# A change to a kernel

A Trainium2 kernel in Tile. Each change is traced through the code before it is run; then its result is given, and at the end why.

## The inputs

From the reference program:

~~~python
D_MODEL = 2048
BATCH = 1
SEQ = 256
DEPTH = 1
SB_HEADS = 8
SB_HEAD_DIM = 128
SB_WIDTH = SB_HEADS * SB_HEAD_DIM
SB_BLOCK = 128
SSD_D_INNER = 2048
SSD_HEAD_DIM = 64
SSD_HEADS = SSD_D_INNER // SSD_HEAD_DIM
SSD_GROUPS = 8
SSD_HEADS_PER_GROUP = SSD_HEADS // SSD_GROUPS
SSD_STATE = 128
SSD_CONV = 4
SSD_CHUNK = 256
SSD_CONV_CH = SSD_D_INNER + 2 * SSD_GROUPS * SSD_STATE
MEM_LEN = 256
MEM_HEADS = 4
MEM_HEAD_DIM = 256
MEM_WIDTH = MEM_HEADS * MEM_HEAD_DIM
N_BRANCHES = 3
NORM_EPS = 1e-6
IN_SPLITS = (SB_WIDTH, SB_WIDTH, SB_WIDTH, SB_WIDTH,
             SSD_D_INNER, SSD_CONV_CH, SSD_HEADS,
             MEM_WIDTH, MEM_WIDTH,
             N_BRANCHES * D_MODEL)
IN_WIDTH = sum(IN_SPLITS)
kernel_name = 'hybrid_stickbreak_ssd_memory_gated'
_drawn_inputs = setup_inputs
def setup_inputs(seed: int = 0) -> dict:
    key = jax.random.key(seed)
    ks = jax.random.split(key, 20)
    def dense(k, fan_in, fan_out):
        return jax.random.normal(k, (DEPTH, fan_in, fan_out), jnp.float32) * fan_in ** -0.5
    def gain(k, dim):
        return 1.0 + 0.02 * jax.random.normal(k, (DEPTH, dim), jnp.float32)
    dt0 = jnp.exp(jax.random.uniform(ks[8], (DEPTH, SSD_HEADS), jnp.float32,
                                     float(np.log(1e-3)), float(np.log(1e-1))))
    dt_bias = dt0 + jnp.log(-jnp.expm1(-dt0))
    a_log = jnp.log(jax.random.uniform(ks[9], (DEPTH, SSD_HEADS), jnp.float32, 1.0, 16.0))
    return {
        'x': jax.random.normal(ks[0], (BATCH, SEQ, D_MODEL), jnp.float32),
        'mem': jax.random.normal(ks[1], (BATCH, MEM_LEN, D_MODEL), jnp.float32),
        'norm_w': gain(ks[2], D_MODEL),
        'mem_norm_w': gain(ks[3], D_MODEL),
        'w_in': dense(ks[4], D_MODEL, IN_WIDTH),
        'b_gate': 0.01 * jax.random.normal(ks[5], (DEPTH, N_BRANCHES * D_MODEL), jnp.float32),
        'conv_w': jax.random.normal(ks[6], (DEPTH, SSD_CONV, SSD_CONV_CH), jnp.float32) * SSD_CONV ** -0.5,
        'conv_b': 0.01 * jax.random.normal(ks[7], (DEPTH, SSD_CONV_CH), jnp.float32),
        'dt_bias': dt_bias,
        'a_log': a_log,
        'd_skip': 1.0 + 0.1 * jax.random.normal(ks[10], (DEPTH, SSD_HEADS), jnp.float32),
        'ssd_norm_w': gain(ks[11], SSD_D_INNER),
        'w_mem_kv': dense(ks[12], D_MODEL, 2 * MEM_WIDTH),
        'w_branch_sb': dense(ks[13], SB_WIDTH, D_MODEL),
        'w_branch_ssd': dense(ks[14], SSD_D_INNER, D_MODEL),
        'w_branch_mem': dense(ks[15], MEM_WIDTH, D_MODEL),
        'w_out': dense(ks[16], D_MODEL, D_MODEL),
        'final_norm_w': 1.0 + 0.02 * jax.random.normal(ks[17], (D_MODEL,), jnp.float32),
    }
def setup_inputs(seed=0):
    import zlib
    import numpy as np
    out = dict(_drawn_inputs(seed))
    spreads = {}
    factors = {'norm_w': 3.555,
     'mem_norm_w': 8.0,
     'b_gate': 26.698,
     'conv_b': 58.076,
     'ssd_norm_w': 48.512,
     'final_norm_w': 8.01,
     'd_skip': 8.0}
    for name, (base, spread) in spreads.items():
        noise = np.random.default_rng([zlib.crc32(name.encode()), seed]).standard_normal(out[name].shape)
        drawn = base * np.exp(spread * noise) if base else spread * noise
        out[name] = __import__('jax').numpy.asarray(drawn.astype(out[name].dtype))
    for name, factor in factors.items():
        out[name] = (out[name] * factor).astype(out[name].dtype)
    return out
~~~

## The kernel

This version passes the check below. Parts that the changes do not touch are left out, as marked.

~~~python
# ... lines 1 to 4 stand in the diff
import concourse.tile as tile
from concourse import mybir
from concourse.masks import make_identity
from concourse._compat import with_exitstack
F32 = mybir.dt.float32
F32R = mybir.dt.float32r
AF = mybir.ActivationFunctionType
ALU = mybir.AluOpType
AX = mybir.AxisListType
P = 128
D = 2048
T = 256
NKT = D // P
GW = 512
# ... lines 19 to 24 stand in the diff
MEM_HEADS = 4
SSD_GROUPS = 8
SSD_HEADS = 32
C_SBQ, C_SBK, C_SBV, C_SBZ = 0, 1024, 2048, 3072
C_SSDZ, C_XBC, C_DT = 4096, 6144, 10240
C_MEMQ, C_MEMZ, C_GATE = 10272, 11296, 12320
# ... lines 31 to 37 left out
):
    nc = tc.nc
    const = ctx.enter_context(tc.tile_pool(name="const", bufs=1))
    big = ctx.enter_context(tc.tile_pool(name="big", bufs=16))
    stage = ctx.enter_context(tc.tile_pool(name="stage", bufs=3))
    tmp = ctx.enter_context(tc.tile_pool(name="tmp", bufs=2))
    sm = ctx.enter_context(tc.tile_pool(name="sm", bufs=4))
    dram = ctx.enter_context(tc.tile_pool(name="dram", bufs=1, space=bass.MemoryType.DRAM))
    psA = ctx.enter_context(tc.tile_pool(name="psA", bufs=4, space=bass.MemoryType.PSUM))
    psB = ctx.enter_context(tc.tile_pool(name="psB", bufs=4, space=bass.MemoryType.PSUM))
    cnt = [0]
    def nm(s):
        cnt[0] += 1
        return f"{s}_{cnt[0]}"
# ... lines 52 to 60 stand in the diff
        return tmp.tile(shape, F32, tag="tq", name=nm(n), bufs=2)
    def small(shape, n="small"):
# ... lines 63 to 71 stand in the diff
    convw = const.tile([P, 4, 32], F32, name="convw")
    normw, ssdw, convb = vecs[:, 0:16], vecs[:, 16:32], vecs[:, 32:64]
    vrows_m = tb([16, P], "vrows_m")
    nc.scalar.dma_start(vrows_m, mem_norm_w.rearrange("(r c) -> r c", c=P))
    ones = const.tile([P, P], F32, name="ones")
    nc.gpsimd.memset(ones, 1.0)
    ident = const.tile([P, P], F32, name="ident")
    make_identity(nc, ident)
    mhalf = const.tile([P, 2], F32, name="mhalf")
    nc.gpsimd.memset(mhalf, -0.5)
# ... lines 82 to 92 stand in the diff
    lower = const.tile([P, P], F32, name="lower")
    nc.gpsimd.affine_select(out=lower, in_=ones, compare_op=ALU.is_ge, fill=0.0,
                            base=0, pattern=[[1, P]], channel_multiplier=-1)
    smask = const.tile([P, 3, P], F32, name="smask")
    nc.gpsimd.memset(smask, 0.0)
    for i in (0, 2):
        nc.gpsimd.affine_select(out=smask[:, i], in_=smask[:, 1], compare_op=ALU.is_gt,
                                fill=NEG, base=0, pattern=[[1, P]], channel_multiplier=-1)
    dmask = const.tile([P, P], F32, name="dmask")
# ... lines 102 to 104 left out
    dtb, arow, drow = hrow[:, 0], hrow[:, 1], hrow[:, 2]
    rs_mem = const.tile([P, 2], F32, name="rs_mem")
    rs_x = const.tile([P, 2], F32, name="rs_x")
    rbc_m = const.tile([P, T], F32, name="rbc_m")
    rbc_x = const.tile([P, T], F32, name="rbc_x")
    dts = const.tile([P, 2, SSD_HEADS], F32, name="dts")
    nac = const.tile([P, 2, SSD_HEADS], F32, name="nac")
    edge = const.tile([P, 2, SSD_HEADS], F32, name="edge")
    def rsqrt_mean(dst, ss, n, k):
        m = small([P, k], "ms")
        nc.gpsimd.tensor_scalar(m, ss, 1.0 / n, EPS, ALU.mult, ALU.add)
        nc.gpsimd.tensor_tensor(dst, m, mhalf[:, 0:k], ALU.pow)
# ... lines 117 to 127 stand in the diff
            self.lo = [slot([P, 8, T], F32R, n + "l") for _ in range(nk // 8)]
# ... lines 129 to 136 stand in the diff
                next(lane[0])
                return
# ... lines 139 to 158 stand in the diff
            raw = load_chunk(w, c0, GW, k0, kc)
            if before is not None:
                before(k0)
            wh = stage.tile([P, kc, GW], F32R, tag="wh", name=nm("wh"))
            wl = stage.tile([P, kc, GW], F32R, tag="wl", name=nm("wl"))
            split(wh, wl, raw)
            for j in range(kc):
                kt = k0 + j
                lh, ll = lhs.at(kt)
                first, last = kt == 0, kt == nk - 1
                if cols:
                    for b in range(4):
                        a = acc[b // 2][:, (b % 2) * T:(b % 2 + 1) * T]
                        bs = slice(b * P, (b + 1) * P)
                        nc.tensor.matmul(a, wh[:, j, bs], lh, start=first and b % 2 == 0,
                                         stop=False, skip_group_check=True)
                        nc.tensor.matmul(a, wh[:, j, bs], ll, start=False, stop=False,
                                         skip_group_check=True)
                        nc.tensor.matmul(a, wl[:, j, bs], lh, start=False, stop=last,
                                         skip_group_check=True)
                    continue
                for t in range(2):
                    a = acc[t]
                    tt = slice(t * P, (t + 1) * P)
                    nc.tensor.matmul(a, lh[:, tt], wh[:, j], start=first, stop=False)
# ... lines 184 to 194 stand in the diff
                nc.vector.tensor_tensor(dst[:, b0 + 2 * pr:b0 + 2 * pr + 2], acc[pr],
                                        scale.unsqueeze(1).to_broadcast([P, 2, T]), ALU.mult)
# ... lines 197 to 207 stand in the diff
                u = tq([P, 2, T], "u")
                nc.vector.tensor_tensor(u, acc[pr], scale.unsqueeze(1).to_broadcast([P, 2, T]),
                                        ALU.mult)
                bs = slice(b0 + 2 * pr, b0 + 2 * pr + 2)
                split(dst.hi[0][:, bs], dst.lo[0][:, bs], u)
        return evac
    def to_split_rows(hi, lo, c0, scales):
        def evac(acc):
            for t in range(2):
                split(hi[:, t, c0:c0 + GW], lo[:, t, c0:c0 + GW], acc[t],
                      scale=scales[:, t:t + 1])
        return evac
    def to_rows(dst, c0, scales):
        def evac(acc):
            for t in range(2):
                nc.scalar.activation(dst[:, t, c0:c0 + GW], acc[t], AF.Copy,
                                     scale=scales[:, t:t + 1])
        return evac
    def load_rows(src, n):
        rows = [slot([P, D], F32, n) for _ in range(2)]
        def part(c0, c1):
            for t in range(2):
                nc.sync.dma_start(rows[t][:, c0:c1], src[t * P:(t + 1) * P, c0:c1])
        return rows, part
    def rows_to_cols(rows, dst, w, k0):
        ps = bank([P, 2, T], "xt")
        for j in range(2):
# ... lines 235 to 251 stand in the diff
    mrows, mload = load_rows(mem, "mrows")
    xrows, xload = load_rows(x, "xrows")
    ss_m = const.tile([P, 2, 4], F32, name="ss_m")
    ss_x = const.tile([P, 2, 4], F32, name="ss_x")
# ... lines 256 to 377 stand in the diff
        for kt in range(NKT):
            for i, part in enumerate(hT.at(kt)):
                nc.tensor.matmul(acc, wd2[:, kt].rearrange("p a b -> p (a b)"), part,
                                 start=(kt + i == 0), stop=(kt == NKT - 1 and i == 1))
            if kt % 4 == 3:
                yield
        dT = tq([64, T], "dT")
        nc.vector.tensor_tensor(dT, acc, rbc_x[0:64], ALU.mult)
        yield
        acc = bank([P, 2, SSD_HEADS], "dtr")
        for t in range(2):
            nc.tensor.matmul(acc[:, t], dT[:, t * P:(t + 1) * P], fold, start=True, stop=True)
        yield
        w = t4([P, 8, 2, SSD_HEADS], "dtw")
        xv, ab, den, r, z, po, adt = (w[:, i] for i in range(7))
        nc.vector.tensor_tensor(xv, acc, dtb.unsqueeze(1).to_broadcast([P, 2, SSD_HEADS]),
# ... lines 394 to 402 stand in the diff
        nc.vector.tensor_tensor(r, r, ab, ALU.mult)
        nc.vector.tensor_tensor(z, r, r, ALU.mult)
        nc.vector.tensor_scalar(po, z, 2.0 / 19.0, 2.0 / 17.0, ALU.mult, ALU.add)
        for k in range(15, 0, -2):
            nc.vector.tensor_tensor(po, po, z, ALU.mult)
            nc.vector.tensor_scalar(po, po, 2.0 / k, None, ALU.add)
            if k % 4 == 3:
                yield
        nc.vector.tensor_tensor(po, po, r, ALU.mult)
        nc.vector.scalar_tensor_tensor(dts.rearrange("p a b -> p (a b)"),
                                       xv.rearrange("p a b -> p (a b)"), 0.0,
                                       po.rearrange("p a b -> p (a b)"), ALU.max, ALU.add)
        nc.vector.tensor_tensor(adt, dts, av.unsqueeze(1).to_broadcast([P, 2, SSD_HEADS]),
                                ALU.mult)
        yield
        ps = bank([P, 3, SSD_HEADS], "acps")
# ... lines 419 to 440 stand in the diff
    for g in range(2):
        gemm(hT, NKT, w_in, C_SBQ + g * GW, to_cols(qS, 4 * g, rbc_x), cols=True)
    for g in range(2):
        gemm(hT, NKT, w_in, C_SBK + g * GW, to_cols(kS, 4 * g, rbc_x), cols=True)
# ... lines 445 to 451 stand in the diff
        nc.tensor.matmul(lg[:, 0:256], kS[:, h, 0:P], qS[:, h], start=True, stop=True)
        nc.tensor.matmul(lg[:, 256:384], kS[:, h, P:T], qS[:, h, P:T], start=True, stop=True)
        yield
# ... lines 455 to 465 stand in the diff
        cu = bank([P, 3 * P], "scu")
        nc.tensor.matmul(cu[:, 0:128], upper, sp[:, 0:128], start=True, stop=True)
        nc.tensor.matmul(cu[:, 128:256], upper, sp[:, 128:256], start=True, stop=False)
        nc.tensor.matmul(cu[:, 128:256], ones, sp[:, 256:384], start=False, stop=True)
# ... lines 470 to 477 stand in the diff
                         skip_group_check=True)
        nc.tensor.matmul(po[:, P:T], vS[:, 1, hs], lm[:, 256:384], start=False, stop=True,
                         skip_group_check=True)
        yield
        o = tq([P, T], "so")
# ... lines 483 to 490 stand in the diff
            for t in range(2):
                nc.scalar.activation(zD[t][:, c0:c0 + GW], acc[t], AF.Copy,
                                     scale=rs_x[:, t:t + 1])
        return evac
    for g in range(4):
        gemm(hT, NKT, w_in, C_SSDZ + g * GW, z_evac(g * GW))
# ... lines 497 to 532 stand in the diff
        xp = bank([P, 2, T], "xp")
        for b in range(2):
            i = 2 * g + b
# ... lines 536 to 543 stand in the diff
        xs = tb([P, 2, T], "xs")
        xe = tq([P, 3, P], "xe")
# ... lines 546 to 594 stand in the diff
        for b in range(2):
# ... lines 596 to 609 stand in the diff
        ps = bank([P, 2, T], "mt")
        for j in range(2):
# ... lines 612 to 626 stand in the diff
        def evac(acc):
            for t in range(2):
                if br == 0:
                    nc.vector.tensor_tensor(merged[t][:, cs], acc[t], sig[:, t], ALU.mult)
                else:
                    nc.vector.tensor_tensor(sig[:, t], acc[t], sig[:, t], ALU.mult)
# ... lines 633 to 646 stand in the diff
            sig = t4([P, 2, GW], "sig")
            gemm(hT, NKT, w_in, C_GATE + g0 + g * GW, gate_evac(g0 + g * GW, sig))
            gemm(src, nk, wb, g * GW, branch_evac(br, g, sig))
    yo = [slot([P, D], F32, "yo") for _ in range(2)]
    fw = slot([P, D], F32, "fw")
    nc.scalar.dma_start(fw, final_norm_w.partition_broadcast(P))
    ssy = const.tile([P, 2, 5], F32, name="ssy")
    msy = const.tile([P, 2], F32, name="msy")
    def out_half(t, g, acc, xr):
        cs = slice(g * GW, (g + 1) * GW)
        nc.vector.tensor_tensor(yo[t][:, cs], acc, xr, ALU.add)
        junk = tq([P, GW], "junk")
        nc.scalar.activation(junk, yo[t][:, cs], AF.Square, accum_out=ssy[:, t, g:g + 1])
        nc.gpsimd.tensor_tensor(yo[t][:, cs], yo[t][:, cs], fw[:, cs], ALU.mult)
        if g == 2:
            s1 = small([P, 1], "fs")
            nc.vector.tensor_reduce(s1, ssy[:, t, 0:3], AX.X, ALU.add)
            nc.vector.tensor_scalar(msy[:, t:t + 1], s1, 1.0 / D, EPS, ALU.mult, ALU.add)
    def last_half(t, acc, xr):
        for i in range(2):
            cs = slice(3 * GW + i * T, 3 * GW + (i + 1) * T)
            ps = slice(i * T, (i + 1) * T)
            nc.vector.tensor_tensor(yo[t][:, cs], acc[:, ps], xr[:, ps], ALU.add)
            junk = tq([P, T], "junk")
            nc.scalar.activation(junk, yo[t][:, cs], AF.Square,
                                 accum_out=ssy[:, t, 3 + i:4 + i])
            nc.gpsimd.tensor_scalar(msy[:, t:t + 1], ssy[:, t, 3 + i:4 + i], 1.0 / D,
                                    msy[:, t:t + 1], ALU.mult, ALU.add)
        rs = small([P, 1], "frs")
        nc.gpsimd.tensor_tensor(rs, msy[:, t:t + 1], mhalf[:, 0:1], ALU.pow)
        cs = slice(3 * GW, D)
        nc.vector.tensor_tensor(yo[t][:, cs], yo[t][:, cs], fw[:, cs], ALU.mult)
        for c0, c1, eng, dma in ((0, 512, nc.vector, nc.sync), (512, 896, nc.scalar, nc.scalar),
                                 (896, 1408, nc.vector, nc.sync),
                                 (1408, 1664, nc.scalar, nc.scalar),
                                 (1664, 2048, nc.vector, nc.sync)):
# ... lines 683 to 693 left out
    def out_evac(g):
        xr = x_chunk(g)
        def evac(acc):
            for t in range(2):
                out_half(t, g, acc[t], xr[:, t])
        return evac
    for g in range(3):
        gemm(mT[0], NKT, w_out, g * GW, out_evac(g))
    g = 3
    xr = x_chunk(g)
    his, los = [], []
    for k0 in range(0, NKT, KC):
        if k0 % 4 == 0:
            his.append(slot([P, 4, GW], F32R, "wlh"))
# ... lines 708 to 713 stand in the diff
        for kt in range(NKT):
            lh, ll = mT[0].at(kt)
            wh, wl = his[kt // 4][:, kt % 4], los[kt // 4][:, kt % 4]
            nc.tensor.matmul(acc, lh[:, tt], wh, start=(kt == 0), stop=False)
            nc.tensor.matmul(acc, lh[:, tt], wl, start=False, stop=False)
            nc.tensor.matmul(acc, ll[:, tt], wh, start=False, stop=(kt == NKT - 1))
# ... lines 720 to 724 left out
def kernel(**inputs):
# ... lines 726 to 730 left out
    for name in _INS:
# ... lines 732 to 735 left out
        args.append(nc.dram_tensor(f"in_{name}_dram", a.shape, mybir.dt.from_np(a.dtype),
# ... lines 737 to 742 left out
~~~

## The check

Each version is built for the chip and then run in the instruction-level simulator with its race detector on. The run must end, and the outputs must be finite and agree with the reference within bounds. A version can fail by a data race, a semaphore race, a deadlock, NaN or inf, wrong values, a read of memory that it has not written, or a refusal by the build. The simulator fills memory that was never written with NaN and refuses most reads of bytes that still belong to an earlier tile. Tile gives a tile its slot at its first write; tiles of one tag take their slots in the order in which the code first writes them, while other ready work may be reordered; a deadlock over slots is found when the kernel is built.

## Change 1, to the kernel above

~~~diff
--- before.py
+++ after.py
@@ -1,4 +1,4 @@
-import math
+import heapq
 from collections import deque
 from contextlib import ExitStack
 import concourse.bass as bass
@@ -19,6 +19,8 @@
 KC = 2
 EPS = 1e-6
 RAWB = 4
+LATE = 3
+STAT = []
 WARM = 8
 NEG = -1.0e30
 SB_HEADS = 8
@@ -52,9 +54,9 @@
     def slot(shape, dt=F32, n="slot"):
         return big.tile(shape, dt, tag="slot", name=nm(n))
     def t4(shape, n="t4"):
-        return tmp.tile(shape, F32, tag="t4", name=nm(n), bufs=3)
+        return tmp.tile(shape, F32, tag="t4", name=nm(n), bufs=2)
     def ta(shape, n):
-        return tmp.tile(shape, F32, tag="ta", name=nm(n), bufs=3)
+        return tmp.tile(shape, F32, tag="ta", name=nm(n), bufs=4)
     def tb(shape, n, dt=F32):
         return tmp.tile(shape, dt, tag="tb", name=nm(n), bufs=4)
     def tq(shape, n):
@@ -63,9 +65,7 @@
         return sm.tile(shape, F32, tag="small", name=nm(n), bufs=12)
     def bank(shape, n="bank"):
         return psB.tile(shape, F32, tag="bank", name=nm(n))
-    pinned = [True]
-    def pin(ins):
-        return tc.keep_in_program_order(ins) if pinned[0] else ins
+    ctx.enter_context(tc.manual_schedule())
     nc.scalar.preload_act_table_set("silu_and_others")
     memw = const.tile([P, 16], F32, name="memw")
     vecs = const.tile([P, 64], F32, name="vecs")
@@ -82,11 +82,13 @@
     fold = const.tile([64, 32], F32, name="fold")
     nc.gpsimd.tensor_tensor(fold, ident[0:64, 0:32], ident[0:64, 32:64], ALU.add)
     warm = bank([P, P], "warm")
-    for _ in range(WARM):
-        nc.tensor.matmul(warm, ones, ones, start=True, stop=True)
+    def keep_warm(n):
+        for _ in range(n):
+            nc.tensor.matmul(warm, ones, ones, start=True, stop=True)
+    keep_warm(WARM)
     vp = bank([P, 16], "vp")
-    pin(nc.tensor.transpose(vp, vrows_m, ident[0:16, 0:16]))
-    pin(nc.vector.tensor_copy(memw, vp))
+    nc.tensor.transpose(vp, vrows_m, ident[0:16, 0:16])
+    nc.vector.tensor_copy(memw, vp)
     upper = const.tile([P, P], F32, name="upper")
     nc.gpsimd.affine_select(out=upper, in_=ones, compare_op=ALU.is_gt, fill=0.0,
                             base=0, pattern=[[-1, P]], channel_multiplier=1)
@@ -117,11 +119,11 @@
     def split(hi, lo, src, scale=None):
         h32 = hi.bitcast(F32)
         if scale is None:
-            pin(nc.scalar.activation(hi, src, AF.Copy))
-            pin(nc.vector.tensor_tensor(lo, src, h32, ALU.subtract))
+            nc.scalar.activation(hi, src, AF.Copy)
+            nc.vector.tensor_tensor(lo, src, h32, ALU.subtract)
         else:
-            pin(nc.scalar.activation(hi, src, AF.Copy, scale=scale))
-            pin(nc.vector.scalar_tensor_tensor(lo, src, scale, h32, ALU.mult, ALU.subtract))
+            nc.scalar.activation(hi, src, AF.Copy, scale=scale)
+            nc.vector.scalar_tensor_tensor(lo, src, scale, h32, ALU.mult, ALU.subtract)
     class Cols:
         def __init__(self, nk, n):
             self.hi = [slot([P, 8, T], F32R, n + "h") for _ in range(nk // 8)]
@@ -129,8 +131,11 @@
         def at(self, kt):
             return self.hi[kt // 8][:, kt % 8], self.lo[kt // 8][:, kt % 8]
     lanes = [deque(), deque()]
-    post = deque()
-    turn = [0]
+    late = []
+    now = [0]
+    def defer(fn, chunks=LATE):
+        cnt[0] += 1
+        heapq.heappush(late, (now[0] + chunks, cnt[0], fn))
     def advance(lane):
         while lane:
             try:
@@ -139,20 +144,27 @@
             except StopIteration:
                 lane.popleft()
     def pump():
-        turn[0] += 1
-        if post:
-            post.popleft()()
-        advance(lanes[turn[0] % 2])
+        now[0] += 1
+        while late and late[0][0] <= now[0]:
+            heapq.heappop(late)[2]()
+        advance(lanes[now[0] % 2])
+    def finish():
+        while lanes[0] or lanes[1]:
+            STAT.append(now[0])
+            for lane in lanes:
+                advance(lane)
     def drain():
-        while lanes[0] or lanes[1] or post:
+        while lanes[0] or lanes[1] or late:
+            STAT.append(now[0])
             pump()
+    def silu(a, chunks=LATE):
+        defer(lambda: nc.scalar.activation(a, a, AF.Silu), chunks)
     def load_chunk(w, c0, width, k0, kc):
         raw = stage.tile([P, kc, width], F32, tag="raw", name=nm("raw"), bufs=RAWB)
         nc.sync.dma_start(
             raw, w[k0 * P:(k0 + kc) * P, c0:c0 + width].rearrange("(k p) n -> p k n", p=P))
         return raw
-    def gemm(lhs, nk, w, c0, evac, cols=False, before=None, pumps=True,
-             sizes=None):
+    def gemm(lhs, nk, w, c0, evac, cols=False, before=None, sizes=None):
         acc = [psA.tile([P, GW], F32, tag="acc", name=nm("acc")) for _ in range(2)]
         k0 = 0
         for kc in sizes or [KC] * (nk // KC):
@@ -184,11 +196,10 @@
                     nc.tensor.matmul(a, lh[:, tt], wl[:, j], start=False, stop=False)
                     nc.tensor.matmul(a, ll[:, tt], wh[:, j], start=False, stop=last)
             k0 += kc
-            if pumps:
-                pump()
+            pump()
         if cols:
             acc = [a.rearrange("p (b t) -> p b t", t=T) for a in acc]
-        evac(acc)
+        defer(lambda: evac(acc))
     def to_cols(dst, b0, scale):
         def evac(acc):
             for pr in range(2):
@@ -197,11 +208,15 @@
         return evac
     def spread(dst, rs):
         dg = tq([P, 2, P], "dg")
+        for t in range(2):
+            nc.vector.tensor_scalar(dg[:, t], ident, rs[:, t:t + 1], None, ALU.mult)
+        yield
         ps = bank([P, T], "rbc")
         for t in range(2):
-            nc.vector.tensor_scalar(dg[:, t], ident, rs[:, t:t + 1], None, ALU.mult)
             nc.tensor.matmul(ps[:, t * P:(t + 1) * P], ones, dg[:, t], start=True, stop=True)
+        yield
         nc.vector.tensor_copy(dst, ps)
+        yield
     def to_split_cols(dst, b0, scale):
         def evac(acc):
             for pr in range(2):
@@ -235,17 +250,19 @@
             for t in range(2):
                 nc.tensor.transpose(ps[:, j, t * P:(t + 1) * P],
                                     rows[t][:, (k0 + j) * P:(k0 + j + 1) * P], ident)
-        for j in range(2):
-            hi, lo = dst.at(k0 + j)
-            split(hi, lo, ps[:, j], scale=w[:, k0 + j:k0 + j + 1])
+        def rest():
+            for j in range(2):
+                hi, lo = dst.at(k0 + j)
+                split(hi, lo, ps[:, j], scale=w[:, k0 + j:k0 + j + 1])
+        return rest
     def row_squares(rows, ss, q):
         for t in range(2):
             junk = tq([P, 512], "junk")
-            pin(nc.scalar.activation(junk, rows[t][:, q * 512:(q + 1) * 512], AF.Square,
-                                     accum_out=ss[:, t, q:q + 1]))
+            nc.scalar.activation(junk, rows[t][:, q * 512:(q + 1) * 512], AF.Square,
+                                     accum_out=ss[:, t, q:q + 1])
     def row_scales(dst, ss):
         s1 = small([P, 2], "s1")
-        pin(nc.vector.tensor_reduce(s1, ss, AX.X, ALU.add))
+        nc.vector.tensor_reduce(s1, ss, AX.X, ALU.add)
         rsqrt_mean(dst, s1, D, 2)
     memT = Cols(NKT, "memT")
     hT = Cols(NKT, "hT")
@@ -256,122 +273,72 @@
     kT = Cols(8, "kT")
     vh = slot([P, 2, 1024], F32R, "vh")
     vl = slot([P, 2, 1024], F32R, "vl")
-    def before0(k0):
-        if k0 % 2:
-            return
-        if k0 == 0:
-            mload(2 * P, 4 * P)
-            mload(4 * P, 8 * P)
-        elif k0 in (2, 4):
-            mload((k0 + 2) * 2 * P, (k0 + 4) * 2 * P)
-        rows_to_cols(mrows, memT, memw, k0)
-    def mem_scales(acc):
-        row_scales(rs_mem, ss_m)
-        to_split_rows(vh, vl, 0, rs_mem)(acc)
-        spread(rbc_m, rs_mem)
-    def x_steps():
-        ps = bank([P, P], "cwp")
-        vrows_a = tb([P, P], "vrows_a")
-        vrows_b = tb([64, P], "vrows_b")
+    rest0 = []
+    vrows_a = tb([P, P], "vrows_a")
+    vrows_b = tb([64, P], "vrows_b")
+    def vec_loads():
         nc.sync.dma_start(vrows_b[0:16], norm_w.rearrange("(r c) -> r c", c=P))
         nc.sync.dma_start(vrows_b[16:32], ssd_norm_w.rearrange("(r c) -> r c", c=P))
         nc.sync.dma_start(vrows_b[32:64], conv_b.rearrange("(r c) -> r c", c=P))
         nc.sync.dma_start(vrows_a, conv_w.rearrange("j (r c) -> (j r) c", c=P))
         for i, v in enumerate((dt_bias, a_log, d_skip)):
             nc.sync.dma_start(hrow[:, i], v.partition_broadcast(P))
-        yield
+    def before0(k0):
+        if k0 == 0:
+            rest = rows_to_cols(mrows, memT, memw, 0)
+            keep_warm(WARM)
+            rest()
+            mload(2 * P, 4 * P)
+        elif k0 == 1:
+            mload(4 * P, 8 * P)
+        else:
+            rest0.pop()()
+            if k0 in (2, 6):
+                mload((k0 + 6) * P, (k0 + 10) * P)
+        if k0 > 0 and k0 < 14:
+            rest0.append(rows_to_cols(mrows, memT, memw, k0 + k0 % 2 + 2 * (k0 % 2 == 0)))
+        if k0 == 6:
+            vec_loads()
+        if k0 >= 8:
+            xload((k0 - 8) * T, (k0 - 6) * T)
+    def x_steps():
+        ps = bank([P, P], "cwp")
         nc.tensor.transpose(ps, vrows_a, ident)
+        ps2 = bank([P, 64], "vecp")
+        nc.tensor.transpose(ps2, vrows_b, ident[0:64, 0:64])
+        yield
         nc.vector.tensor_copy(convw.rearrange("p a b -> p (a b)"), ps)
-        ps = bank([P, 64], "vecp")
-        nc.tensor.transpose(ps, vrows_b, ident[0:64, 0:64])
-        nc.vector.tensor_copy(vecs, ps)
-        yield
-        for k0 in range(0, NKT, 2):
-            rows_to_cols(xrows, hT, normw, k0)
-            if k0 >= 8:
-                row_squares(xrows, ss_x, (k0 - 8) // 2)
+        nc.vector.tensor_copy(vecs, ps2)
+        lanes[1].append(x_pairs(2))
+        yield from x_pairs(0)
+        row_scales(rs_x, ss_x)
+        yield
+        yield from spread(rbc_x, rs_x)
+    def x_pairs(k1):
+        rest = None
+        for k0 in range(k1, NKT, 4):
+            if rest:
+                rest()
+            rest = rows_to_cols(xrows, hT, normw, k0)
+            if k0 in (4, 6, 8, 10):
+                row_squares(xrows, ss_x, (k0 - 4) // 2)
             yield
-        row_scales(rs_x, ss_x)
-        spread(rbc_x, rs_x)
+        rest()
+        yield
     mload(0, 2 * P)
     def later(acc):
         for q in range(4):
-            post.append(lambda q=q: row_squares(mrows, ss_m, q))
-        post.append(lambda: mem_scales(acc))
-    gemm(memT, NKT, w_mem_kv, 1024, later, before=before0, pumps=False,
+            defer(lambda q=q: row_squares(mrows, ss_m, q), q)
+        defer(lambda: row_scales(rs_mem, ss_m), 3)
+        defer(lambda: to_split_rows(vh, vl, 0, rs_mem)(acc), 5)
+        defer(lambda: lanes[1].appendleft(spread(rbc_m, rs_mem)), 5)
+    gemm(memT, NKT, w_mem_kv, 1024, later, before=before0,
          sizes=[1, 1] + [2] * 7)
-    pinned[0] = False
-    for q in range(4):
-        xload(q * 512, (q + 1) * 512)
     lanes[0].append(x_steps())
     gemm(memT, NKT, w_mem_kv, 1024 + GW, to_split_rows(vh, vl, GW, rs_mem))
     for g in range(2):
         gemm(memT, NKT, w_mem_kv, g * GW, to_split_cols(kT, 4 * g, rbc_m), cols=True)
-    drain()
-    wdt = tb([P, NKT, SSD_HEADS], "wdt")
-    nc.sync.dma_start(wdt, w_in[:, C_DT:C_DT + SSD_HEADS].rearrange("(k p) n -> p k n", p=P))
-    wd2 = tmp.tile([P, NKT, 2, SSD_HEADS], F32R, tag="t4", name=nm("wd2"), bufs=3)
-    split(wd2[:, :, 0], wd2[:, :, 1], wdt)
-    qM = Cols(8, "qM")
-    zM = slot([P, 8, T], F32, "zM")
-    zS = slot([P, 8, T], F32, "zS")
-    for g in range(2):
-        gemm(hT, NKT, w_in, C_MEMQ + g * GW, to_split_cols(qM, 4 * g, rbc_x), cols=True)
-    for dst, c0 in ((zM, C_MEMZ), (zS, C_SBZ)):
-        for g in range(2):
-            gemm(hT, NKT, w_in, c0 + g * GW, to_cols(dst, 4 * g, rbc_x), cols=True)
-    for z in (zM, zS):
-        for q in range(2):
-            ins = nc.scalar.activation(z[:, 4 * q:4 * q + 4], z[:, 4 * q:4 * q + 4], AF.Silu)
-    with tc.issue_after(ins.ins):
-        explog = nc.scalar.preload_act_table_set("natural_log_exp_and_others")
-    oM = Cols(8, "oM")
-    def mem_head(h):
-        lg = bank([P, 2, T], "mlg")
-        for t in range(2):
-            for d in range(2):
-                qh, ql = (a[:, t * P:(t + 1) * P] for a in qM.at(2 * h + d))
-                kh, kl = kT.at(2 * h + d)
-                nc.tensor.matmul(lg[:, t], qh, kh, start=(d == 0), stop=False)
-                nc.tensor.matmul(lg[:, t], qh, kl, start=False, stop=False)
-                nc.tensor.matmul(lg[:, t], ql, kh, start=False, stop=(d == 1))
-        yield
-        mx = small([P, 2], "mx")
-        nc.vector.tensor_reduce(mx, lg, AX.X, ALU.max)
-        nmx = small([P, 2], "nmx")
-        nc.vector.tensor_scalar(nmx, mx, -1.0 / 16.0, None, ALU.mult)
-        pr = ta([P, 2, T], "mpr")
-        sums = small([P, 2], "sums")
-        with tc.issue_after(explog.ins):
-            for t in range(2):
-                nc.scalar.activation(pr[:, t], lg[:, t], AF.Exp, bias=nmx[:, t:t + 1],
-                                     scale=1.0 / 16.0, accum_out=sums[:, t:t + 1])
-        rec = small([P, 2], "rec")
-        nc.vector.reciprocal(rec, sums)
-        for t in range(2):
-            nc.vector.tensor_scalar(pr[:, t], pr[:, t], rec[:, t:t + 1], None, ALU.mult)
-        yield
-        pp = bank([P, 2, T], "mpp")
-        for m in range(2):
-            for t in range(2):
-                nc.tensor.transpose(pp[:, m, t * P:(t + 1) * P], pr[:, t, m * P:(m + 1) * P],
-                                    ident)
-        ph = tb([P, 2, T], "mph", F32R)
-        pl = tb([P, 2, T], "mpl", F32R)
-        split(ph, pl, pp)
-        yield
-        po = bank([P, 2, T], "mpo")
-        for d in range(2):
-            for m in range(2):
-                cs = slice(h * T + d * P, h * T + (d + 1) * P)
-                nc.tensor.matmul(po[:, d], vh[:, m, cs], ph[:, m], start=(m == 0), stop=False)
-                nc.tensor.matmul(po[:, d], vh[:, m, cs], pl[:, m], start=False, stop=False)
-                nc.tensor.matmul(po[:, d], vl[:, m, cs], ph[:, m], start=False, stop=(m == 1))
-        yield
-        o = tq([P, 2, T], "mo")
-        nc.vector.tensor_tensor(o, po, zM[:, 2 * h:2 * h + 2], ALU.mult)
-        split(oM.hi[0][:, 2 * h:2 * h + 2], oM.lo[0][:, 2 * h:2 * h + 2], o)
-        yield
+    finish()
     acT = dram.tile([SSD_HEADS, T], F32, name="acT")
     def dt_steps():
         acc = bank([64, T], "dtp")
@@ -394,9 +361,8 @@
                                 ALU.add)
         av = w[:, 7, 0]
         nc.scalar.activation(ab, xv, AF.Abs)
-        with tc.issue_after(explog.ins):
-            nc.scalar.activation(ab, ab, AF.Exp, scale=-1.0)
-            nc.scalar.activation(av, arow, AF.Exp)
+        nc.scalar.activation(ab, ab, AF.Exp, scale=-1.0)
+        nc.scalar.activation(av, arow, AF.Exp)
         yield
         nc.vector.tensor_scalar(den, ab, 2.0, None, ALU.add)
         nc.vector.reciprocal(r, den)
@@ -419,22 +385,90 @@
         nc.tensor.matmul(ps[:, 0], lower, adt[:, 0], start=True, stop=True)
         nc.tensor.matmul(ps[:, 1], lower, adt[:, 1], start=True, stop=True)
         nc.tensor.matmul(ps[:, 2], ones, adt[:, 0], start=True, stop=True)
+        yield
         nc.vector.tensor_copy(nac, ps[:, 0:2])
         nc.vector.tensor_tensor(edge[:, 0], nac[:, 0], ps[:, 2], ALU.subtract)
         nc.vector.tensor_scalar(edge[:, 1], nac[:, 1], -1.0, None, ALU.mult)
-        with tc.issue_after(explog.ins):
-            nc.scalar.activation(edge, edge, AF.Exp)
+        nc.scalar.activation(edge, edge, AF.Exp)
         yield
         pt = bank([SSD_HEADS, T], "act")
         for t in range(2):
             nc.tensor.transpose(pt[:, t * P:(t + 1) * P], nac[:, t], ident)
+        yield
         at = tq([SSD_HEADS, T], "at")
         nc.vector.tensor_scalar(at, pt, -1.0, None, ALU.mult)
         nc.scalar.dma_start(acT, at)
         yield
-    lanes[0].append(dt_steps())
-    for h in range(MEM_HEADS):
-        lanes[1 - h % 2].append(mem_head(h))
+    wdt = tb([P, NKT, SSD_HEADS], "wdt")
+    nc.sync.dma_start(wdt, w_in[:, C_DT:C_DT + SSD_HEADS].rearrange("(k p) n -> p k n", p=P))
+    wd2 = tmp.tile([P, NKT, 2, SSD_HEADS], F32R, tag="t4", name=nm("wd2"), bufs=2)
+    def start_dt():
+        split(wd2[:, :, 0], wd2[:, :, 1], wdt)
+        lanes[0].append(dt_steps())
+    defer(start_dt, 4)
+    qM = Cols(8, "qM")
+    zM = slot([P, 8, T], F32, "zM")
+    zS = slot([P, 8, T], F32, "zS")
+    for g in range(2):
+        gemm(hT, NKT, w_in, C_MEMQ + g * GW, to_split_cols(qM, 4 * g, rbc_x), cols=True)
+    for dst, c0 in ((zM, C_MEMZ), (zS, C_SBZ)):
+        for g in range(2):
+            gemm(hT, NKT, w_in, c0 + g * GW, to_cols(dst, 4 * g, rbc_x), cols=True)
+    oM = Cols(8, "oM")
+    def mem_head(h):
+        lg = bank([P, 2, T], "mlg")
+        for t in range(2):
+            for d in range(2):
+                qh, ql = (a[:, t * P:(t + 1) * P] for a in qM.at(2 * h + d))
+                kh, kl = kT.at(2 * h + d)
+                nc.tensor.matmul(lg[:, t], qh, kh, start=(d == 0), stop=False)
+                nc.tensor.matmul(lg[:, t], qh, kl, start=False, stop=False)
+                nc.tensor.matmul(lg[:, t], ql, kh, start=False, stop=(d == 1))
+        yield
+        mx = small([P, 2], "mx")
+        nc.vector.tensor_reduce(mx, lg, AX.X, ALU.max)
+        nmx = small([P, 2], "nmx")
+        nc.vector.tensor_scalar(nmx, mx, -1.0 / 16.0, None, ALU.mult)
+        pr = ta([P, 2, T], "mpr")
+        sums = small([P, 2], "sums")
+        for t in range(2):
+            nc.scalar.activation(pr[:, t], lg[:, t], AF.Exp, bias=nmx[:, t:t + 1],
+                                 scale=1.0 / 16.0, accum_out=sums[:, t:t + 1])
+        rec = small([P, 2], "rec")
+        nc.vector.reciprocal(rec, sums)
+        for t in range(2):
+            nc.vector.tensor_scalar(pr[:, t], pr[:, t], rec[:, t:t + 1], None, ALU.mult)
+        yield
+        pp = bank([P, 2, T], "mpp")
+        for m in range(2):
+            for t in range(2):
+                nc.tensor.transpose(pp[:, m, t * P:(t + 1) * P], pr[:, t, m * P:(m + 1) * P],
+                                    ident)
+        yield
+        ph = tb([P, 2, T], "mph", F32R)
+        pl = tb([P, 2, T], "mpl", F32R)
+        split(ph, pl, pp)
+        yield
+        po = bank([P, 2, T], "mpo")
+        for d in range(2):
+            for m in range(2):
+                cs = slice(h * T + d * P, h * T + (d + 1) * P)
+                nc.tensor.matmul(po[:, d], vh[:, m, cs], ph[:, m], start=(m == 0), stop=False)
+                nc.tensor.matmul(po[:, d], vh[:, m, cs], pl[:, m], start=False, stop=False)
+                nc.tensor.matmul(po[:, d], vl[:, m, cs], ph[:, m], start=False, stop=(m == 1))
+        yield
+        o = tq([P, 2, T], "mo")
+        nc.vector.tensor_tensor(o, po, zM[:, 2 * h:2 * h + 2], ALU.mult)
+        split(oM.hi[0][:, 2 * h:2 * h + 2], oM.lo[0][:, 2 * h:2 * h + 2], o)
+        yield
+    def start_mem():
+        nc.scalar.preload_act_table_set("natural_log_exp_and_others")
+        for h in range(MEM_HEADS):
+            lanes[1 - h % 2].append(mem_head(h))
+    for z in (zM, zS):
+        for q in range(2):
+            silu(z[:, 4 * q:4 * q + 4])
+    defer(start_mem)
     qS = slot([P, 8, T], F32, "qS")
     kS = slot([P, 8, T], F32, "kS")
     vS = slot([P, 2, 1024], F32, "vS")
@@ -445,7 +479,6 @@
     for g in range(2):
         gemm(hT, NKT, w_in, C_SBV + g * GW, to_rows(vS, g * GW, rs_x))
     oS = Cols(8, "oS")
-    sb_last = []
     def sb_head(h):
         hs = slice(h * P, (h + 1) * P)
         lg = bank([P, 3 * P], "slg")
@@ -455,11 +488,12 @@
         lm = ta([P, 3 * P], "lm")
         nc.vector.scalar_tensor_tensor(lm, lg, 128.0 ** -0.5,
                                        smask.rearrange("p a b -> p (a b)"), ALU.mult, ALU.add)
+        yield
         sp = tb([P, 3 * P], "sp")
         nc.scalar.activation(sp, lm, AF.Abs)
-        with tc.issue_after(explog.ins):
-            nc.scalar.activation(sp, sp, AF.Exp, scale=-1.0)
-            nc.scalar.activation(sp, sp, AF.Ln, bias=ones[:, 0:1])
+        nc.scalar.activation(sp, sp, AF.Exp, scale=-1.0)
+        nc.scalar.activation(sp, sp, AF.Ln, bias=ones[:, 0:1])
+        yield
         nc.vector.scalar_tensor_tensor(sp, lm, 0.0, sp, ALU.max, ALU.add)
         nc.gpsimd.tensor_tensor(lm, lm, sp, ALU.subtract)
         yield
@@ -470,8 +504,8 @@
         nc.tensor.matmul(cu[:, 256:384], upper, sp[:, 256:384], start=True, stop=True)
         yield
         nc.vector.tensor_tensor(lm, lm, cu, ALU.subtract)
-        with tc.issue_after(explog.ins):
-            sb_last.append(nc.scalar.activation(lm, lm, AF.Exp))
+        yield
+        nc.scalar.activation(lm, lm, AF.Exp)
         yield
         po = bank([P, T], "spo")
         nc.tensor.matmul(po, vS[:, 0, hs], lm[:, 0:256], start=True, stop=False,
@@ -483,8 +517,10 @@
         nc.vector.tensor_tensor(o, po, zS[:, h], ALU.mult)
         split(oS.hi[0][:, h], oS.lo[0][:, h], o)
         yield
-    for h in range(SB_HEADS):
-        lanes[h % 2].append(sb_head(h))
+    def start_sb():
+        for h in range(SB_HEADS):
+            lanes[h % 2].append(sb_head(h))
+    defer(start_sb)
     zD = [slot([P, D], F32, "zD") for _ in range(2)]
     def z_evac(c0):
         def evac(acc):
@@ -497,36 +533,28 @@
     cT = [slot([P, 8, T], F32, "cT") for _ in range(4)]
     def conv_evac(g):
         def evac(acc):
-            for pr in range(2):
-                u2 = tq([P, 2, T], "cu")
-                nc.vector.tensor_tensor(u2, acc[pr], rbc_x.unsqueeze(1).to_broadcast([P, 2, T]),
-                                        ALU.mult)
-                for b in range(2):
-                    post.append(lambda i=4 * g + 2 * pr + b, u=u2[:, b]: taps(u, i))
-        def taps(u, i):
+            for b in range(4):
+                defer(lambda b=b: taps(acc[b // 2][:, b % 2], 4 * g + b), 2 * b)
+        def taps(src, i):
+            u = tmp.tile([P, T], F32, tag="cu", name=nm("cu"), bufs=2)
+            nc.vector.tensor_tensor(u, src, rbc_x, ALU.mult)
             a = cT[i // 8][:, i % 8]
-            nc.scalar.activation(a, u, AF.Identity, bias=convb[:, i:i + 1],
-                                 scale=convw[:, 3, i:i + 1])
+            nc.vector.tensor_scalar(a, u, convw[:, 3, i:i + 1], convb[:, i:i + 1], ALU.mult,
+                                    ALU.add)
             for s in range(1, 4):
                 nc.vector.scalar_tensor_tensor(a[:, s:T], u[:, 0:T - s],
                                                convw[:, 3 - s, i:i + 1], a[:, s:T],
                                                ALU.mult, ALU.add)
         return evac
-    def silu(a):
-        while len(sb_last) < SB_HEADS:
-            yield
-        with tc.issue_after(sb_last[-1].ins):
-            nc.scalar.activation(a, a, AF.Silu)
-        yield
+    waiting = [zD[i // 2][:, (i % 2) * 1024:(i % 2 + 1) * 1024] for i in range(4)]
     for i, g in enumerate((4, 5, 6, 7, 0, 1, 2, 3)):
         gemm(hT, NKT, w_in, C_XBC + g * GW, conv_evac(g), cols=True)
-        if i < 4:
-            lanes[i % 2].append(silu(zD[i // 2][:, (i % 2) * 1024:(i % 2 + 1) * 1024]))
-    while post:
-        pump()
-    for g in (4, 5, 6, 7, 0, 1, 2, 3):
-        lanes[g % 2].append(silu(cT[g // 2][:, 4 * (g % 2):4 * (g % 2) + 4]))
+        waiting.append(cT[g // 2][:, 4 * (g % 2):4 * (g % 2) + 4])
+        if i >= 4:
+            for j in range(3):
+                silu(waiting.pop(0), 10 if not waiting else 1 + j)
     oD = []
+    ssd_done = []
     def ssd_group(g):
         heads = slice(4 * g, 4 * g + 4)
         cs = slice(g * T, (g + 1) * T)
@@ -536,8 +564,12 @@
             for t in range(2):
                 nc.tensor.transpose(xp[:, t, b * P:(b + 1) * P],
                                     cT[i // 8][:, i % 8, t * P:(t + 1) * P], ident)
-        d = t4([P, 4, 2, P], "dec")
-        nc.sync.dma_start(d.rearrange("p h q t -> p h (q t)"), acT[heads].partition_broadcast(P))
+        dec = []
+        for h0 in (4 * g, 4 * g + 2):
+            d = ta([P, 2, 2, P], "dec")
+            nc.scalar.dma_start(d.rearrange("p h q t -> p h (q t)"),
+                                acT[h0:h0 + 2].partition_broadcast(P))
+            dec.append(d)
         yield
         xn = tb([P, 2, T], "xn")
         nc.scalar.activation(xn, xp, AF.Copy)
@@ -546,49 +578,59 @@
         by_head = lambda a: a.rearrange("p (h c) -> p h c", c=64)
         wide = lambda a: a[:, heads].unsqueeze(2).to_broadcast([P, 4, 64])
         xoff = xe[:, 0:2].rearrange("p a b -> p (a b)")
+        for i, d in enumerate(dec):
+            d4 = d.rearrange("p h q t -> p (h q) t")
+            nc.gpsimd.tensor_tensor(d4, d4, dmask.unsqueeze(1).to_broadcast([P, 4, P]), ALU.add)
+            for q in range(2):
+                h2 = slice(4 * g + 2 * i, 4 * g + 2 * i + 2)
+                nc.gpsimd.tensor_tensor(d[:, :, q], d[:, :, q],
+                                        nac[:, q, h2].unsqueeze(2).to_broadcast([P, 2, P]),
+                                        ALU.add)
         for t in range(2):
             nc.gpsimd.tensor_tensor(by_head(xs[:, t]), by_head(xn[:, t]), wide(dts[:, t]),
                                     ALU.mult)
             nc.gpsimd.tensor_tensor(by_head(xn[:, t]), by_head(xn[:, t]), wide(drow), ALU.mult)
         nc.gpsimd.tensor_tensor(by_head(xoff), by_head(xs[:, 0]), wide(edge[:, 0]), ALU.mult)
-        d8 = d.rearrange("p h q t -> p (h q) t")
-        nc.gpsimd.tensor_tensor(d8, d8, dmask.unsqueeze(1).to_broadcast([P, 8, P]), ALU.add)
-        for q in range(2):
-            nc.gpsimd.tensor_tensor(d[:, :, q], d[:, :, q],
-                                    nac[:, q, heads].unsqueeze(2).to_broadcast([P, 4, P]),
-                                    ALU.add)
         cb = bank([P, 4, P], "cb")
         bT, cTT = cT[2], cT[3]
         nc.tensor.matmul(cb[:, 0:2], bT[:, g, 0:P], cTT[:, g], start=True, stop=True)
         nc.tensor.matmul(cb[:, 2], bT[:, g, P:T], cTT[:, g, P:T], start=True, stop=True)
         yield
         nc.scalar.activation(xe[:, 2], cb[:, 1], AF.Copy)
-        nc.scalar.activation(d, d, AF.Exp)
-        yield
-        nc.vector.tensor_tensor(d, d, cb[:, 0:3:2].unsqueeze(1).to_broadcast([P, 4, 2, P]),
-                                ALU.mult)
+        for d in dec:
+            nc.scalar.activation(d, d, AF.Exp)
+        yield
+        for d in dec:
+            nc.vector.tensor_tensor(d, d, cb[:, 0:3:2].unsqueeze(1).to_broadcast([P, 2, 2, P]),
+                                    ALU.mult)
         yield
         y = bank([P, 2, T], "y")
         for e in range(4):
             xc = slice(e * 64, (e + 1) * 64)
             for q in range(2):
-                nc.tensor.matmul(y[:, q, xc], d[:, e, q], xs[:, q, xc], start=True, stop=True)
+                nc.tensor.matmul(y[:, q, xc], dec[e // 2][:, e % 2, q], xs[:, q, xc], start=True, stop=True)
         off = bank([P, T], "off")
         nc.tensor.matmul(off, xe[:, 2], xoff, start=True, stop=True)
         yield
         nc.vector.tensor_tensor(by_head(xoff), by_head(off), wide(edge[:, 1]), ALU.mult)
-        nc.gpsimd.tensor_tensor(xn[:, 1], xn[:, 1], xoff, ALU.add)
+        nc.vector.tensor_tensor(xn[:, 1], xn[:, 1], xoff, ALU.add)
         nc.vector.tensor_tensor(xn, y, xn, ALU.add)
         ss = small([P, 2], "gss")
         for t in range(2):
-            nc.gpsimd.tensor_tensor(xn[:, t], xn[:, t], zD[t][:, cs], ALU.mult)
+            nc.vector.tensor_tensor(xn[:, t], xn[:, t], zD[t][:, cs], ALU.mult)
+        yield
+        for t in range(2):
             nc.scalar.activation(xs[:, t], xn[:, t], AF.Square, accum_out=ss[:, t:t + 1])
         rs = small([P, 2], "grs")
         rsqrt_mean(rs, ss, T, 2)
+        yield
         for t in range(2):
             nc.scalar.activation(zD[t][:, cs], xn[:, t], AF.Copy, scale=rs[:, t:t + 1])
+        ssd_done.append(g)
         yield
     def ssd_cols(g):
+        while len(ssd_done) < SSD_GROUPS:
+            yield
         if not oD:
             oD.append(Cols(NKT, "oD"))
         ot = bank([P, 2, T], "dot")
@@ -596,14 +638,17 @@
             c = (2 * g + b) * P
             for t in range(2):
                 nc.tensor.transpose(ot[:, b, t * P:(t + 1) * P], zD[t][:, c:c + P], ident)
+        yield
         for b in range(2):
             hi, lo = oD[0].at(2 * g + b)
             split(hi, lo, ot[:, b], scale=ssdw[:, 2 * g + b:2 * g + b + 1])
         yield
-    for i in range(SSD_GROUPS):
-        lanes[i % 2].append(ssd_group(i))
-    for i in range(SSD_GROUPS):
-        lanes[i % 2].append(ssd_cols(i))
+    def start_ssd():
+        for i in range(SSD_GROUPS):
+            lanes[i % 2].append(ssd_group(i))
+        for i in range(SSD_GROUPS):
+            lanes[i % 2].append(ssd_cols(i))
+    defer(start_ssd, 4)
     merged = [slot([P, D], F32, "merged") for _ in range(2)]
     mT = []
     def merged_cols(k0):
@@ -612,15 +657,15 @@
             for t in range(2):
                 nc.tensor.transpose(ps[:, j, t * P:(t + 1) * P],
                                     merged[t][:, (k0 + j) * P:(k0 + j + 1) * P], ident)
-        split(mT[0].hi[k0 // 8][:, k0 % 8:k0 % 8 + 2], mT[0].lo[k0 // 8][:, k0 % 8:k0 % 8 + 2],
-              ps)
+        defer(lambda: split(mT[0].hi[k0 // 8][:, k0 % 8:k0 % 8 + 2],
+                            mT[0].lo[k0 // 8][:, k0 % 8:k0 % 8 + 2], ps), 2)
     def gate_evac(c0, sig):
         nc.scalar.dma_start(sig[:, 0], b_gate[c0:c0 + GW].partition_broadcast(P))
         def evac(acc):
             for t in (1, 0):
                 nc.vector.scalar_tensor_tensor(sig[:, t], acc[t], rs_x[:, t:t + 1], sig[:, 0],
                                                ALU.mult, ALU.add)
-            nc.scalar.activation(sig, sig, AF.Sigmoid)
+            defer(lambda: nc.scalar.activation(sig, sig, AF.Sigmoid), 1)
         return evac
     def branch_evac(br, g, sig):
         cs = slice(g * GW, (g + 1) * GW)
@@ -633,14 +678,13 @@
                     nc.gpsimd.tensor_tensor(merged[t][:, cs], merged[t][:, cs], sig[:, t],
                                             ALU.add)
             if br == 2:
-                post.append(lambda: None)
                 for pr in range(2):
-                    post.append(lambda pr=pr: merged_cols(4 * g + 2 * pr))
+                    defer(lambda pr=pr: merged_cols(4 * g + 2 * pr), 1)
         return evac
     branches = ((4096, oM, 8, w_branch_mem), (0, oS, 8, w_branch_sb), (2048, None, 16, w_branch_ssd))
     for br, (g0, src, nk, wb) in enumerate(branches):
         if br == 2:
-            drain()
+            finish()
             mT.append(Cols(NKT, "mT"))
             src = oD[0]
         for g in range(4):
@@ -708,6 +752,7 @@
             los.append(slot([P, 4, GW], F32R, "wll"))
         raw = load_chunk(w_out, g * GW, GW, k0, KC)
         split(his[-1][:, k0 % 4:k0 % 4 + KC], los[-1][:, k0 % 4:k0 % 4 + KC], raw)
+    drain()
     for t in range(2):
         acc = psA.tile([P, GW], F32, tag="acc", name=nm("acc"))
         tt = slice(t * P, (t + 1) * P)
~~~

### Trace

1. The diff in order, without judgement.
 - Header: `heapq`, `LATE = 3`, `STAT`.
 - Pools: `t4` goes 3 to 2 buffers, `ta` 3 to 4. `pin` goes, and `tc.manual_schedule()` is entered.
 - `keep_warm` reuses the PSUM tile `warm`.
 - `post` becomes the heap `late`. `pump` advances `now`, runs due entries, then advances `lanes[now[0] % 2]`. `finish` advances lanes only.
 - `gemm` always pumps and defers its evacuation by 3 chunks (psA banks).
 - `spread` becomes a generator with three yields. `rows_to_cols` returns `rest`.
 - The mem/x prologue is rewritten: `before0`, `vec_loads`, `x_steps`, `x_pairs`, `later` (tags `bank`, `tb`, `tq`; tiles `ss_m`, `ss_x`, `rs_x`, `rbc_x`).
 - The dt, mem and sb generators gain yields and deferred starts.
 - Conv taps use a tag `cu`. Decay tiles become two `ta` tiles per group. `ssd_cols` waits on `ssd_done`. Merge and sigmoid work is deferred. `drain()` precedes the last matmuls.

2. `before0` with sizes `[1, 1] + [2] * 7`, so k0 = 0, 1, 2, 4, ..., 14. At 0, columns 0,1 are transposed and split. At 1 the index is 1+1+0 = 2. At 2 it is 4, and at 12 it is 14. Does any matmul read an unsplit column? At k0=2 `rest0.pop()()` splits 2,3 before the matmuls of 2,3, and at 14 it splits 14,15. Row loads: 0..2P first, 2P..4P at k0=0, 4P..8P at 1, 8P..12P at 2, 12P..16P at 6. Transposes of 8,9 happen at k0=6 and of 12,13 at k0=10, each after its load. `xload` covers 0..2048 over k0=8..14. This closes.

3. psA timing. The first gemm pumps nine times, so it ends at now=9, and `defer(lambda: evac(acc))` is due at 12. `later` runs at 12 and schedules squares q=0..3 for 12..15, `row_scales(rs_mem, ss_m)` for 15, the accumulator split for 17 and `lanes[1].appendleft(spread(rbc_m, rs_mem))` for 17. The entry counter puts squares q=3 before the scales at 15. The second gemm covers pumps 10..17. The third gemm needs banks of the first, whose last read is issued in pump 17, before the third's first matmul. No cycle there.

4. Lane 0. `lanes[0].append(x_steps())` happens at now=9, so its steps fall on even pumps.
 - 10: the transposes of `vrows_a` and `vrows_b`, then yield.
 - 12: copies, `lanes[1].append(x_pairs(2))`, then `yield from x_pairs(0)` does k0=0.
 - 14: k0=4, squares q=0.
 - 16: k0=8, squares q=2.
 - 18: k0=12.
 - 20: last `rest()`, yield.
 - 22: `row_scales(rs_x, ss_x)`.

5. Lane 1 steps fall on odd pumps.
 - 13: k0=2.
 - 15: k0=6, squares q=1.
 - 17: the due heap entries run before `advance`, so `spread(rbc_m, rs_mem)` now stands at the left and does its `dg` step.
 - 19: its matmuls.
 - 21: its copy to `rbc_m`, yield.
 - 23: StopIteration pops it, and `x_pairs(2)` resumes with k0=10, where `if k0 in (4, 6, 8, 10)` issues squares q=3.
 - 25: k0=14. 27: last `rest()`.

6. Does `row_scales` at pump 22 read anything that pump 23 writes? It runs `nc.vector.tensor_reduce(s1, ss, AX.X, ALU.add)` over all of `ss_x`, shape [P, 2, 4]. Column 3 is written only by `accum_out=ss[:, t, q:q + 1]` with q=(10-4)//2=3, issued at pump 23. The tile is made by `ss_x = const.tile([P, 2, 4], F32, name="ss_x")`, and the printed code between there and the reduction has no memset of it. The dependency tracker can order a read only after writes already traced, so the late write becomes a write-after-read and cannot supply the value.

7. Could the heap delay change this? `later` cannot fire before 12, since `now` is 9 when deferred, and its fifth chunk is 17. `x_pairs(2)` has had only pumps 13 and 15 by then. Without the inserted `spread`, k0=10 would have come at 17 and the reduction at 22 would be safe. The three generator steps push it to 23, one pump too late. The order is fixed in Python, so it holds on every schedule.

8. Consequence: column 3 of both halves still has the NaN fill, and `s1`, `rs_x` and then `rbc_x` depend on it. `rbc_x` scales every projection of `hT`. `hT` itself is complete by pump 27, and `rbc_m` (pump 21) precedes its first use at 28.

9. Remaining places, for a failure in the build before simulation.
 - psB in the x prologue: one bank per lane's pending `xt`, plus one for `spread`, at most 3 of 4.
 - `tq`: `dg` is held over 17..19 with no other taker.
 - `dt_steps` needs about 16 advances, 32 chunks, inside the 48 chunks of MEMQ, MEMZ and SBZ. `t4` with `wd2` and `dtw` fits 2.

10. Big slots. Up to the first x work, mrows 2, xrows 2, memT 4, hT 4, kT 2, vh, vl make 16. In the conv phase hT 4, oM 2, oS 2, zS, zD 2, qS, kS, vS make 14, and cT[2], cT[3] make 16. cT[0] is first written about chunk 75 after the sb start, while the last head's reads of `qS` and `kS` come near chunk 60. No slot cycle.

11. Ssd phase. Two groups hold 2 `xe` of `tq`, 4 `dec` of `ta`, and xn, xs as 4 of `tb`. Each pool just fits. `ssd_cols` spins on `len(ssd_done)`, but `finish` advances both lanes, so the other lane completes its groups. `oD` takes 4 slots only after all groups are done, when `cT` is free. In the last part `drain()` empties `late` before `mT[0]` is read.

12. Weighing. One certain fault stands: the reduction of `ss_x` is issued one pump before its column 3 is first written. It is a read of never-written memory. No deadlock or refusal was found that would precede it. The forecast is failure by that read, with the NaN label as the nearest alternative.

Verdict before the run: it reads memory that it has not written, or goes out of bounds (chance of passing: 4 in 100).

### Result

The version read memory that it had not written, or went out of bounds.

~~~text
RuntimeError: Attempt to read data for sbuf tensor ss_x_146 (id: 39) accessed memory that's partially uninitialized
~~~

## Trying a fix

Steps 4 to 7 found this fault. The message's `ss_x_146` is the `ss_x` tile: its column 3 is written at pump 23, one pump after `row_scales(rs_x, ss_x)` reads it at 22. A repair must issue all four squares before the mem `spread` takes lane 1 at 17.

~~~diff
--- before.py
+++ after.py
@@ -321,6 +321,6 @@
                 rest()
             rest = rows_to_cols(xrows, hT, normw, k0)
-            if k0 in (4, 6, 8, 10):
-                row_squares(xrows, ss_x, (k0 - 4) // 2)
+            if k0 in (2, 4, 6, 8):
+                row_squares(xrows, ss_x, (k0 - 2) // 2)
             yield
         rest()
~~~

The squares now fall at pumps 13, 14, 15 and 16, so all four columns of `ss_x` precede the reduction at 22. `xload` has issued every quarter by k0=14 of the first gemm. The `junk` tiles come before `dg` at 17, so no `tq` tile is held across them, and no slot or yield is added. The remaining risk is a later fault in the deferred conv, SSD or merge work that the stop hid; their counts appear to close. Chance of passing: 80 in 100.

The patched version passed the check.

The run confirms that no uninitialized read, deadlock or wrong value is left under the check; the patched version was not run on a chip. The patch cures the fault: every square is issued before the reduction, with no wait or yield added, and nothing of the change is given up. "must issue all four squares before the mem `spread`" is too strict: before the reduction at 22 is enough. The order still rests on pump counts across two lanes.

## Why change 1 failed

The rule comes from the code: a `const` tile with no earlier write, read before its producer is traced, holds nothing, and a read cannot be ordered behind a write traced later. Before the change `x_steps` itself issued all four squares ahead of its own `row_scales`, so no second lane could delay one. By the code a chip would sum leftover bytes, so it is harmed too.

The trace in hindsight. Steps 4 to 6 decided it, and their pump counts hold. Step 7 correctly isolates the cause.

Step 8 is false in "`rbc_x` scales every projection of `hT`": `to_rows(vS, g * GW, rs_x)`, `z_evac` and `gate_evac` scale by `rs_x`. Both carry the fault, so the conclusion stands. The last sentence of step 11 holds only for the final column group: the three calls `gemm(mT[0], NKT, w_out, g * GW, out_evac(g))` read `mT[0]` before `drain()`. There the due counts protect the reads, since the last split falls in the sixth pump of the first of these calls, before its matmuls at `kt` 12.

The message settles the read of unwritten `ss_x`. The patched version keeps the pools and lanes of steps 9 to 11 and passed, so the absence of a slot deadlock there is borne out in the check.

To carry over. When the writers of one tile are divided between round-robin lanes and the reader sits in one lane, count the turns of both lanes, including generators inserted at the front, and confirm that every write the reader needs is issued before the read.
